# A change to a kernel

A Trainium2 kernel in raw Bass. Each change is traced through the code before it is run; then its result is given, and at the end why.

## The inputs

From the reference program:

~~~python
D_MODEL = 1024
BATCH = 1
SEQ = 512
DEPTH = 2
GRID_W = 64
CTX_LEN = 256
MLA_HEADS = 8
MLA_Q_LORA = 256
MLA_KV_LORA = 128
MLA_NOPE = 64
MLA_ROPE = 32
MLA_V = 64
ROPE_BASE = 10000.0
ATTN_QUERY_BLOCK = 128
FNET_GROUPS = 4
FNET_GROUP_DIM = 128
FNET_WIDTH = FNET_GROUPS * FNET_GROUP_DIM
NAT_HEADS = 8
NAT_HEAD_DIM = 64
NAT_WIDTH = NAT_HEADS * NAT_HEAD_DIM
NAT_WIN_H = 8
NAT_WIN_W = 16
N_BRANCHES = 3
IN_SIZES = (MLA_Q_LORA, MLA_KV_LORA, MLA_ROPE, FNET_WIDTH, NAT_WIDTH, NAT_WIDTH, NAT_WIDTH, N_BRANCHES * D_MODEL)
IN_DIM = sum(IN_SIZES)
N_GROUPS = 4
EXPERTS_PER_GROUP = 8
N_EXPERTS = N_GROUPS * EXPERTS_PER_GROUP
TOP_K = 2
D_EXPERT = 512
MOE_BLOCK = 128
LN_EPS = 1e-6
kernel_name = 'hybrid_mla_fnet_natten_hmoe_dit'
~~~

The reference program's inputs, by name, type and shape:

~~~text
x: float32 [1, 512, 1024]
c: float32 [1, 1024]
ctx: float32 [1, 256, 1024]
c_ctx: float32 [1024]
w_ada: float32 [2, 1024, 6144]
b_ada: float32 [2, 6144]
w_in: float32 [2, 1024, 5536]
b_in: float32 [2, 5536]
q_norm_g: float32 [2, 256]
kv_norm_g: float32 [2, 128]
w_uq: float32 [2, 256, 768]
w_uk: float32 [2, 128, 512]
w_uv: float32 [2, 128, 512]
rpb: float32 [2, 8, 15, 31]
w_o_mla: float32 [2, 512, 1024]
w_o_fnet: float32 [2, 512, 1024]
w_o_nat: float32 [2, 512, 1024]
w_out: float32 [2, 1024, 1024]
b_out: float32 [2, 1024]
ln1_g: float32 [2, 1024]
ln1_b: float32 [2, 1024]
w_rg: float32 [2, 1024, 4]
b_rg: float32 [2, 4]
w_re: float32 [2, 1024, 32]
b_re: float32 [2, 32]
w_gate_e: float32 [2, 32, 1024, 512]
w_up_e: float32 [2, 32, 1024, 512]
w_down_e: float32 [2, 32, 512, 1024]
ln2_g: float32 [2, 1024]
ln2_b: float32 [2, 1024]
~~~

## The kernel

This version passes the check below. Parts that the changes do not touch are left out, as marked.

~~~python
from contextlib import ExitStack
import numpy as np
import concourse.bass as bass
from concourse import mybir
F32 = mybir.dt.float32
I32 = mybir.dt.int32
F32R = mybir.dt.float32r
BF16 = mybir.dt.bfloat16
U32 = mybir.dt.uint32
ALU = mybir.AluOpType
ACT = mybir.ActivationFunctionType
AX_X = mybir.AxisListType.X
P = 128
D = 1024
DEPTH = 2
SEQ, CTX = 512, 256
TOK = SEQ + CTX
NTILES = TOK // P
CTX_TILES = CTX // P
KD = D // P
GRID_W = 64
ROWS = SEQ // GRID_W
# ... lines 23 to 35 left out
FE = 512
# ... lines 37 to 41 left out
NX = 21
RAW = 8
# ... lines 44 to 48 left out
EPS = 1e-6
ALPHA = float((2 * DEPTH) ** 0.25)
# ... lines 51 to 64 left out
C_TOKF = C_PICK + 4
# ... lines 66 to 141 left out
    steps, last, i = [("rows", 0, 0)], [], 0
# ... lines 143 to 155 left out
        last, i = now, n
# ... lines 157 to 171 left out
def program(nc, a, out):
    cst_d, dft_d, tok_d, zero_d = a["cst"], a["dft"], a["tok"], a["zeros"]
    h_d = nc.dram_tensor("h_rows", [2 * TOK, D], F32, kind="Internal").ap()
    y_d = nc.dram_tensor("y_rows", [2 * TOK, D], F32, kind="Internal").ap()
    slot_d = [nc.dram_tensor(f"slot_tok{n}", [SLOTS, 1], I32, kind="Internal").ap() for n in range(DEPTH)]
    mod_ds = [nc.dram_tensor(f"mod_rows{n}", [96, P], F32, kind="Internal").ap() for n in range(DEPTH)]
    x_d = nc.dram_tensor("x_rows", [SEQ, D], F32, kind="Internal").ap()
    rpb_d = nc.dram_tensor("rpb_rows", [HEADS * 15, BCOL, RP], F32, kind="Internal").ap()
    rep_d = nc.dram_tensor("rpb_rep", [HEADS, ROWS, ROWS, BCOL * (RP - 1)], F32, kind="Internal").ap()
    with ExitStack() as ctx:
        def sb(name, shape, dt=F32):
            return ctx.enter_context(nc.sbuf_tensor(name, shape, dt))
        def sem(name):
            return ctx.enter_context(nc.semaphore(name))
# ... lines 186 to 198 left out
        x_sb = sb("x_sb", [P, NTILES, D])
# ... lines 200 to 209 left out
        mv = sb("mv", [P, NTILES, 2])
        rstd = sb("rstd", [P, NTILES])
        mv2 = sb("mv2", [P, NTILES, 2])
        rstd2 = sb("rstd2", [P, NTILES])
# ... lines 214 to 247 left out
        z2 = [ar(157, D), ar(161, D)]
# ... lines 249 to 264 left out
        KBIAS = (26, 104)
        bias = [ar3(kb, 2 * ROWS, 96) for kb in KBIAS]
# ... lines 267 to 292 left out
        rows = {n: ar(kb, D) for n, kb in (("ln_g", 92), ("ln_b", 96), ("bout", 100), ("ga0", 104), ("ga1", 108),
                                           ("sc0", 112), ("sc1", 116), ("sh0", 120), ("sh1", 124))}
        tt8, h8, hTt = [ar(32, D), ar(36, D)], [ar(40, D), ar(44, D), ar(144, D)], [ar3(136, KD, P), ar3(140, KD, P)]
        def whole(name, kb, off, shape):
            t = nc.alloc_sbuf_tensor_at(name, [P, int(np.prod(shape))], BF16, offset=arena_at + 1024 * kb + 4 * off)
# ... lines 298 to 303 stand in the diff
        half_row, cap_row, all_row, next_row, xs = [rk[:, 128 + 32 * k:160 + 32 * k] for k in range(5)]
        to_block, n5 = rk[0:NE, 288:303], rk[0:NE, 304:304 + MAXB]
        fixed_oh = rk[:, 312:336]
        fixed_base, fixed_part = [whole(f"fixed_named{off}", 152, off, (2, NTILES, FIXED // 2)) for off in (400, 416)]
# ... lines 308 to 313 left out
        em = whole("chosen", 128, 1408, (NTILES, NE))
        em_f = ar(128, 192, 1408).rearrange("p (a b) -> p a b", a=NTILES)
        raw = [ar3(16 * at, KD, 512) for at in RAW_AT]
        xb = [ar(136 + 4 * b, D) for b in range(2)]
# ... lines 318 to 320 left out
        yb = [ar(128 + 4 * b, D) for b in range(2)]
        share = [[ar(kb, P), ar(kb, P, P)] for kb in (152, 153, 154, 155, 165, 166)]
        wg, wu, wd = [[ar3(kb + 48 * n, *shape) for n in range(2)] for kb, shape in
                      ((0, (KD, FE)), (16, (KD, FE)), (32, (4, D)))]
        rows2 = {n: ar(112 + 4 * k, D) for k, n in enumerate(["ln_g", "ln_b", "gf0", "gf1"])}
        yg = [[ar(kb, D), ar(kb + 4, D)] for kb in (128, 136, 144, 80)]
        t12 = [ar(104, D), ar(108, D)]
# ... lines 328 to 346 left out
        stats_ready = sem("stats_ready")
# ... lines 348 to 365 left out
        hrow_ready = sem("hrow_ready")
        x_ready = sem("x_ready")
        h_out = [sem("h_out0"), sem("h_out1"), sem("h_out2")]
# ... lines 369 to 374 stand in the diff
        up_in = sem("up_weights_in")
        graw_in = [sem(f"graw_in{r}") for r in range(GRAW)]
        rows_got = [sem("rows_got0"), sem("rows_got1")]
# ... lines 378 to 384 left out
        extra = [{k: sem(f"x{n}_{k}") for k in
                  ("ids0", "ids1", "rows0", "rows1", "wg0", "wg1", "wu0", "wu1", "wd0", "wd1",
                   "pe", "dve", "act", "y", "y_out", "go")} for n in range(DEPTH)]
# ... lines 388 to 400 left out
        def qtiles(L):
            return list(range(NTILES)) if L < DEPTH - 1 else list(range(CTX_TILES, NTILES))
        def qblocks(L):
            return BLOCKS if L < DEPTH - 1 else BLOCKS[:1]
        def nat_schedule(L):
            items = [(hp, t) for hp in range(PAIRS) for t in qtiles(L)]
# ... lines 407 to 415 left out
        def schedule(L):
            items = [(h, t) for h in range(HEADS) for t in qtiles(L)]
            per, steps = len(qtiles(L)), [("head", 0)]
# ... lines 419 to 428 left out
        ITEMS = [HEADS * len(qtiles(L)) for L in range(DEPTH)]
        IB = [0, ITEMS[0]]
        def before(L):
            return sum(len(qtiles(k)) for k in range(L))
        def stored(L, b):
            return sum(32 for k in range(L) for n in range(len(qtiles(k))) if n % 3 == b)
# ... lines 435 to 440 stand in the diff
            return 2 * n + 2
        def first_norm(n):
            return 2 * n if n else 1
        def second_norm(L, n):
            return min(2 * n + 3, 2 * len(qtiles(L)))
        def merge_norm(L, n):
            return RB(L, "s12") + (first_norm(n) if L + 1 < DEPTH else n + 1)
        def next_norm(L, n):
            return RB(L, "s12") + second_norm(L, n)
        def NIB(L):
            return PAIRS * before(L)
        def ZB(L, stage):
            return 2 * NTILES * L + {"h1": 0, "cq": NTILES}[stage]
        def mod_jobs(L):
            own = [(L, j) for j in range(MOD_FIRST, MOD_CHUNKS)]
            nxt = [(L + 1, j) for j in range(MOD_FIRST) if L + 1 < DEPTH]
# ... lines 457 to 459 left out
        def MJ(L):
            return sum(len(mod_jobs(k)) for k in range(L))
        def GS(L):
            return sum(24 * len(qblocks(k)) for k in range(L))
        def PS(L):
            return sum(16 * len(qblocks(k)) for k in range(L))
# ... lines 466 to 476 left out
        def part_of(L, name, m=0):
# ... lines 478 to 481 left out
        CB = [5 * L for L in range(DEPTH)]
# ... lines 483 to 485 left out
        unit_at = {u: (n, k) for n, pack in enumerate(packs) for k, u in enumerate(pack)}
        def loads_of(n, L):
            per = [sum(len(packs[m]) for m in range(n % RAW, to, RAW)) for to in (len(packs), n + 1)]
            return 16 * (per[0] * L + per[1])
        products = [(part, i) for part, i, half in plan if part in ("gate", "up") and half == 0]
        nth = {u: n for n, u in enumerate(products)}
        MOD_AT = ("rows", 6, 0)
        def blocks_to(L, i):
            return sum(1 for k in range(NB) if k % 2 == i % 2) * L + i // 2 + 1
# ... lines 495 to 499 left out
        def _(pe):
# ... lines 501 to 524 left out
            def mix(L, n):
                pe.wait_ge(g_in[n], 32 * (1 + sum(n < len(qtiles(k)) for k in range(L))))
                if n >= 2:
                    pe.wait_ge(t_ready, before(L) + n - 1)
                for half in range(2):
                    for k in range(2):
                        last = pe.matmul(slot[n % 2][:, half * 512:(half + 1) * 512], share[n][k],
                                         yg[n % 4][k][:, half * 512:(half + 1) * 512], start=(k == 0), stop=(k == 1))
                last.then_inc(mixed, 1)
            def keep_clock(bank, count):
                for _ in range(count):
# ... lines 536 to 541 left out
            def modulation(L):
                if L == 0:
                    pe.wait_ge(cond_ready, 1)
                    base = len(vgroups)
                    def summed(n):
                        pe.wait_ge(vec_taken, base + n + 1)
# ... lines 548 to 621 left out
            for L in range(DEPTH):
                qt, qb = qtiles(L), qblocks(L)
# ... lines 624 to 645 left out
                for name, hi, blocks in (("f", f_hi, qb), ("nq", n_hi, qb)):
                    by_column(name, hi, blocks, True)
                    if name == "f":
# ... lines 649 to 661 left out
                        for g in range(GROUPS):
                            for o, nn in qb:
                                base, kt, low = (0, SEQ // P, nn // 2) if nn == SEQ else (SEQ // P * (SEQ + 1), CTX // P, nn // 2)
# ... lines 665 to 995 left out
                def rows_turned(i):
                    pe.wait_ge(rows_got[i % 2], 16 * blocks_to(L, i))
                    x = xb[i % 2].rearrange("p (q j) -> p j q", j=KD)
                    for half, (bank, groups) in enumerate(((vec, vgroups), (act, agroups))):
# ... lines 1000 to 1031 left out
                for step in plan:
                    part, i, half = step
                    if part == "rows":
# ... lines 1035 to 1045 left out
                    if step == MOD_AT and L + 1 < DEPTH:
# ... lines 1047 to 1050 left out
                count = pe.value_load(ctl[0:1, NX:NX + 1], min_val=0, max_val=NX)
                def extra_block(j, b, it):
                    with pe.If(count > j):
                        pe.wait_ge(X[f"rows{b}"], it * 16 + 16)
# ... lines 1055 to 1089 left out
                if L + 1 == DEPTH:
                    barrier("pe", pe)
        @block.vector
        def _(dve):
            st = {"v": 0, "s": 0, "c": 0}
            def link(ins):
                st["c"] += 1
                ins.then_inc(chain, 1)
                dve.wait_ge(chain, st["c"])
# ... lines 1099 to 1107 left out
            def moments(src, n, into):
                for k in range(2):
                    last = dve.bn_stats(stat[:, n, k, :], src[:, k * 512:(k + 1) * 512])
                link(last)
                return dve.bn_aggr(into[:, n, :], stat[:, n, :, :])
            def merge_first(L, n):
                t = qtiles(L)[n]
                c = 0 if t >= CTX_TILES else 1
                T = t12[n % 2]
                if n == 0:
                    dve.wait_ge(rows12_in, 96 + 64 * L)
                if n >= 2:
                    dve.wait_ge(x_ready, before(L) + n - 1)
# ... lines 1121 to 1133 stand in the diff
            def mod_begin(L):
                ps = take()
                dve.tensor_copy(bT[:, :], ps[:, 0:40]).then_inc(vec_taken, 1)
# ... lines 1137 to 1180 left out
            moments(x_sb[:, 0, :], 0, mv).then_inc(stats_ready, 1)
            moments(x_sb[:, 1, :], 1, mv).then_inc(stats_ready, 1)
            for t in range(2):
                dve.wait_ge(rstd_ready, t + 1)
                dve.tensor_scalar(z2[t], x_sb[:, t, :], mv[:, t, 0:1], rstd[:, t:t + 1],
                                  ALU.subtract, ALU.mult).then_inc(z_ready, 1)
            mod_chunk(MOD_FIRST - 1)
            mod_end(0)
            for L in range(DEPTH):
                qt, qb = qtiles(L), qblocks(L)
                wl = w_low[chunk_at(L, "nv") % 2]
                def lower(name, m, to, src, hi):
                    dve.wait_ge(w_upper, part_of(L, name, m) + 1)
                    dve.tensor_tensor(to, src, hi.bitcast(F32), ALU.subtract).then_inc(w_lower, 1)
# ... lines 1195 to 1197 left out
                def tile_lower(t):
                    dve.wait_ge(hT_split[0], NTILES * L + t + 1)
                    dve.tensor_tensor(low_tiles[:, t, :, :], h_row[t % 2],
                                      hT_hi[:, :, t * P:(t + 1) * P].bitcast(F32), ALU.subtract).then_inc(hT_split[1], 1)
# ... lines 1202 to 1210 left out
                def centred(t):
                    dve.wait_ge(rstd_ready, RB(L, "h1") + t + 1)
                    if t >= 2:
                        dve.wait_ge(groups_done, mark["z_used", L, t - 2, 1])
                    dve.tensor_scalar(z2[t % 2], x_sb[:, t, :], mv[:, t, 0:1], rstd[:, t:t + 1],
                                      ALU.subtract, ALU.mult).then_inc(z_ready, 1)
# ... lines 1217 to 1220 left out
                if L == 0:
# ... lines 1222 to 1224 left out
                    moments(x_sb[:, 2, :], 2, mv).then_inc(stats_ready, 1)
                    for t in range(2, NTILES):
                        if t + 1 < NTILES:
                            dve.wait_ge(x_in[t], 32)
                            moments(x_sb[:, t + 1, :], t + 1, mv).then_inc(stats_ready, 1)
# ... lines 1230 to 1233 left out
                else:
                    merge_first(L - 1, 0)
                    merge_first(L - 1, 1)
                    for t in range(NTILES):
                        merge_last(L - 1, t)
                        dve.wait_ge(x_ready, before(L - 1) + t + 1)
                        moments(x_sb[:, t, :], t, mv).then_inc(stats_ready, 1)
# ... lines 1241 to 1260 left out
                for m in range(4):
# ... lines 1262 to 1264 left out
                    if m == 0:
# ... lines 1266 to 1269 left out
                        dve.tensor_tensor(w_low[n][:, KD - 1, 0:LATENT], W[n][:, KD - 1, 0:LATENT],
                                          cq_last[:, 0, :].bitcast(F32), ALU.subtract).then_inc(w_lower, 1)
                dve.wait_ge(mla_in, 16 * NMLA * (L + 1))
                dve.wait_ge(groups_done, mark["dft_done", L])
                def normed(t):
                    dve.wait_ge(rstd_ready, RB(L, "cq") + t + 1)
# ... lines 1276 to 1279 left out
                def view(x, first, dims):
                    base = x[:, first:first + 1]
# ... lines 1282 to 1302 left out
                for t in range(NTILES):
# ... lines 1304 to 1318 left out
                    dve.tensor_scalar(mv[:, t, 1:2], mv2[:, t, 1:2], 1.0 / KV_LORA, EPS, ALU.mult, ALU.add
                                      ).then_inc(stats_ready, 1)
# ... lines 1321 to 1383 left out
                def gate_lower(u):
                    dve.wait_ge(w_upper, gate_part(L, u) + 1)
                    dve.tensor_tensor(gate_halves(u)[1], graw[u % GRAW], gate_halves(u)[0].bitcast(F32), ALU.subtract
                                      ).then_inc(w_lower, 1)
                def grid_attention():
                    nib = NIB(L)
                    for step in nat_schedule(L):
                        kind, i, hp, t = step
                        lt = t - CTX_TILES
                        if kind == "score":
                            if i % len(qt) == 0:
                                dve.wait_ge(bias_in[hp % 2], 128 * (PAIRS // 2 * L + hp // 2 + 1))
                            s = take_slot((nib + i) % 2)
                            for e in range(2):
# ... lines 1398 to 1401 left out
                                add = bias[hp % 2][:, ROWS * e:ROWS * e + ROWS, o:o + BCOL * n]
# ... lines 1403 to 1412 left out
                        if kind == "value":
# ... lines 1414 to 1423 left out
                            if i == PAIRS * len(qt) - 3:
# ... lines 1425 to 1430 left out
                def out_lower(b, k):
# ... lines 1432 to 1434 left out
                    dve.tensor_tensor(oT_lo[b % 2][:, k, used], oT[b][:, k, used],
                                      hT_tmp[k % 2][:, 0, used].bitcast(F32), ALU.subtract).then_inc(o_lower, 1)
# ... lines 1437 to 1439 left out
                for u in range(SLICES):
# ... lines 1441 to 1445 left out
                    for o, nn in qb:
                        ps = take()
                        dve.wait_ge(act_taken, gate_act[GS(L) + n])
                        dst = mT[:, mt, o:o + nn] if b == 0 else sg[n % 2][:, 0:nn]
                        dve.tensor_tensor(dst, ps[:, 0:nn], sg[n % 2][:, 0:nn], ALU.mult).then_inc(vec_taken, 1)
# ... lines 1451 to 1456 stand in the diff
                def residual(n):
                    t = qt[n]
                    c = 0 if t >= CTX_TILES else 1
                    T = tt8[n % 2]
# ... lines 1461 to 1463 left out
                    dve.tensor_tensor(T, s[:, :], rows["bout"], ALU.add).then_inc(slot_taken_v, 1)
                    dve.wait_ge(slot_taken_v, before(L) + n + 1)
                    link(dve.tensor_tensor(T, T, rows[f"ga{c}"], ALU.mult))
                    if t < CTX_TILES:
# ... lines 1468 to 1492 stand in the diff
                        dve.wait_ge(groups_done, mark["h8_used", L, n - 3])
                    dve.scalar_tensor_tensor(h8[n % 3], T, rstd2[:, t:t + 1], rows[f"sh{c}"], ALU.mult, ALU.add
# ... lines 1495 to 1561 left out
                link(dve.tensor_tensor(s1[4], top8[:, :, 1:2], top8[:, :, 0:1], ALU.subtract))
                dve.tensor_tensor(g, g, bc(s1[0], NG), ALU.subtract).then_inc(route_v, 1)
                base = cst[:, C_TOKF:C_TOKF + 2 * NTILES].rearrange("p (k a) -> p k a", k=2)[:, :, qt[0]:qt[0] + nq]
                fixed = fixed_oh[:, 0:2 * nq * (FIXED // 2)].rearrange("p (k a b) -> p k a b", k=2, a=nq)
                link(dve.tensor_tensor(fixed, oh[:, :, 0:nq, 0:FIXED:2], oh[:, :, 0:nq, 1:FIXED:2], ALU.add))
                for k in range(2):
                    dve.tensor_tensor(fixed_base[:, k, 0:nq, :], fixed[:, k], bc(base[:, k, :].unsqueeze(2), FIXED // 2), ALU.mult)
# ... lines 1569 to 1604 left out
                dve.tensor_tensor(xe[0:NE, 1:2], xe[0:NE, 2:3], ps[0:NE, 160:161], ALU.subtract).then_inc(vec_taken, 1)
# ... lines 1606 to 1635 left out
                def extra_lists():
# ... lines 1637 to 1643 left out
                    link(dve.tensor_tensor(xs, xs, all_row, ALU.subtract))
# ... lines 1645 to 1667 left out
                for step in plan:
                    part, i, half = step
                    if part == "rows" and i:
# ... lines 1671 to 1682 left out
                    if step == MOD_AT and L + 1 < DEPTH:
# ... lines 1684 to 1687 left out
                count = dve.value_load(ctl[0:1, NX:NX + 1], min_val=0, max_val=NX)
                def extra_block(j, b, it):
                    with dve.If(count > j):
# ... lines 1691 to 1707 left out
                for n in range(nq):
                    for k in range(2):
                        last = dve.tensor_scalar(share[n][k], ident, wtok[:, n, k:k + 1], None, ALU.mult)
                last.then_inc(share_ready, 1)
                if L + 1 == DEPTH:
# ... lines 1713 to 1720 left out
        def _(act):
# ... lines 1722 to 1729 left out
            for L in range(DEPTH):
                qt, qb = qtiles(L), qblocks(L)
# ... lines 1732 to 1743 left out
                def value_upper():
                    n = chunk_at(L, "nv")
                    act.wait_ge(w_full[n % 2], 16 * (n // 2 + 1))
                    for m in range(2):
                        ks = slice(4 * m, 4 * m + 4)
                        act.copy(nv_hi[:, ks, :], W[n % 2][:, ks, :]).then_inc(w_upper, 1)
                def centred(t):
# ... lines 1751 to 1760 stand in the diff
                    c = 0 if t >= CTX_TILES else 1
                    if t >= 2:
                        act.wait_ge(hT_split[1], NTILES * L + t - 1)
                    for half in range(2):
                        ps = take()
                        for q in range(4):
                            k = 4 * half + q
                            last = act.activation(h_row[t % 2][:, k, :], ps[:, q * P:(q + 1) * P], ACT.Identity,
                                                  bias=modT[:, c, k:k + 1], scale=modT[:, c, 8 + k:9 + k])
# ... lines 1770 to 1775 stand in the diff
                    upper_slice("f", m, f_hi)
                for c, (name, dst, blocks) in enumerate((("f", fT, qb), ("nq", nqT, qb), ("nk", nkT, BLOCKS))):
                    hi = f_hi if name == "f" else n_hi
                    for m in range(4):
                        for o, nn in blocks:
# ... lines 1781 to 1785 left out
                            for to, at, count in parts:
                                last = act.activation(dst[:, m, to:to + count], ps[:, at:at + count], ACT.Identity,
                                                      bias=bT[:, col:col + 1], scale=1.0)
# ... lines 1789 to 1791 left out
                        if name == "nk" and m:
# ... lines 1793 to 1795 left out
                            for t in (2 * m - 2, 2 * m - 1):
                                ps = take()
                                for k in range(3) if t in qt else (2,):
                                    last = act.activation(cnT[:, k, t * P:(t + 1) * P], ps[:, k * P:(k + 1) * P],
                                                          ACT.Copy, scale=gT[:, k:k + 1])
# ... lines 1801 to 1809 left out
                    if name == "f":
                        act.wait_ge(vec_taken, mark["nv_done", L])
                        for t in qt:
# ... lines 1813 to 1831 left out
                def latent_attention():
                    ib = IB[L]
                    for step in schedule(L):
# ... lines 1835 to 1841 left out
                        if kind == "score":
# ... lines 1843 to 1846 left out
                            act.activation(PR[i % 2][:, 0:nk], slot[(ib + i) % 2][:, 0:nk], ACT.Exp,
                                           bias=nmx[:, k:k + 1], scale=1.0, accum_out=rsum[:, k:k + 1]
# ... lines 1849 to 1865 left out
                def grid_attention():
                    nib = NIB(L)
                    for step in nat_schedule(L):
                        kind, i, hp, t = step
                        lt = t - CTX_TILES
                        if kind == "score":
                            nk = 512 if lt >= 0 else CTX
                            for e in range(2):
                                act.wait_ge(nat_max, 2 * (nib + i) + e + 1)
                                k = 2 * (i % 4) + e
                                act.activation(by_rows(PRn[i % 2][:, 512 * e:512 * e + nk]),
                                               slot[(nib + i) % 2][:, 512 * e:512 * e + nk].rearrange(
                                                   "p (r b j) -> p r b j", r=ROWS, j=BCOL), ACT.Exp,
                                               bias=nat_nmx[:, k:k + 1], scale=-1.0, accum_out=nat_sum[:, k:k + 1]
# ... lines 1880 to 1885 left out
                        if kind == "value":
# ... lines 1887 to 1890 left out
                            if i == PAIRS * len(qt) - 4:
# ... lines 1892 to 1909 left out
                for u in range(SLICES):
# ... lines 1911 to 1917 left out
                    for o, nn in qb:
# ... lines 1919 to 1922 left out
                        act.activation(sg[n % 2][:, 0:nn], ps[:, 0:nn], ACT.Sigmoid, bias=bT[:, col:col + 1],
                                       scale=1.0).then_inc(act_taken, 1)
                        if b == 0:
                            used.append((vec_taken, gate_vec[GS(L) + n]))
                        else:
# ... lines 1928 to 1933 stand in the diff
                        act.copy(hTt[n % 2][:, 4 * half:4 * half + 4, :].rearrange("p a b -> p (a b)"), ps[:, :]
                                 ).then_inc(act_taken, 1)
                def store_rows(n):
                    t = qt[n]
                    act.wait_ge(hrow_ready, before(L) + n + 1)
# ... lines 1939 to 1954 stand in the diff
                act.activation(rt[:, 0:nq, 12:13], rt[:, 0:nq, 12:13], ACT.Exp).then_inc(route_a, 1)
                for part, i, half in plan:
                    if part == "rows":
# ... lines 1958 to 1977 left out
                count = act.value_load(ctl[0:1, NX:NX + 1], min_val=0, max_val=NX)
                def extra_block(j, b, it):
                    with act.If(count > j):
# ... lines 1981 to 1988 left out
                if L + 1 == DEPTH:
                    barrier("act", act)
        @block.gpsimd
        def _(pool):
            st = {"r": 0, "p": 0, "sum": 0}
            nh = cst[:, C_NH:C_NH + 2]
            def link(ins):
# ... lines 1996 to 2005 stand in the diff
            pool.memset(rpb_z, NEG).then_inc(rpb_zero, 1)
            pool.wait_ge(consts_in, 16 * NCONST)
            for L in range(DEPTH):
                qt, qb = qtiles(L), qblocks(L)
                nq = len(qt)
# ... lines 2011 to 2017 left out
                def mod_quarter(n, q):
# ... lines 2019 to 2024 left out
                    src = a["w_ada"][of, 256 * q:256 * q + 256, j * 512:(j + 1) * 512]
                    pool.dma_start(ada[i % 6], src.rearrange("(k p) n -> p k n", p=P)).then_inc(ada_quarter[i % 6], 16)
# ... lines 2027 to 2036 left out
                def tile_lower(t):
# ... lines 2038 to 2040 left out
                    pool.tensor_tensor(low_tiles[:, t, :, :], h_row[t % 2],
                                       hT_hi[:, :, t * P:(t + 1) * P].bitcast(F32), ALU.subtract).then_inc(hT_split[1], 1)
                if L == 0:
                    for t in range(NTILES):
                        if t == 5:
# ... lines 2046 to 2053 stand in the diff
                        link(pool.tensor_scalar(tmp, mv[:, t, 1:2], EPS, None, ALU.add))
                        link(pool.tensor_tensor(rstd[:, t:t + 1], tmp, nh[:, 0:1], ALU.pow))
                        pool.tensor_scalar(nmr[:, t:t + 1], mv[:, t, 0:1], rstd[:, t:t + 1], -1.0, ALU.mult, ALU.mult
                                           ).then_inc(rstd_ready, 1)
                        st["r"] += 1
# ... lines 2059 to 2065 stand in the diff
                    for q in range(4):
                        if n < len(jobs) and not (n == 0 and q in early):
                            mod_quarter(n, q)
# ... lines 2069 to 2075 left out
                for t in range(NTILES):
                    pool.wait_ge(stats_ready, st["r"] + 1)
                    at = slice(0, 2) if t in qtiles(L) else slice(1, 2)
                    pool.tensor_tensor(rms[:, t, at], mv[:, t, at], nh[:, at], ALU.pow).then_inc(rstd_ready, 1)
# ... lines 2080 to 2088 left out
                for b in range(2):
                    if b == 1:
                        barrier("pool", pool)
                    w = bias[b]
# ... lines 2093 to 2096 left out
                for u in range(SLICES):
                    for o, nn in qb:
                        if u >= 8:
                            pool.wait_ge(vec_taken, gate_vec[GS(L) + n])
                            if st["sum"]:
                                pool.wait_ge(pool_sum, st["sum"])
                            dst = mT[:, u % 8, o:o + nn]
# ... lines 2104 to 2112 stand in the diff
                    return bass.IndirectOffsetOnAxis(ap=ap, axis=0)
                def rows_of(i):
                    if i >= 2:
# ... lines 2116 to 2134 left out
                if L + 1 < DEPTH:
# ... lines 2136 to 2141 left out
                for k in range(2):
                    for n, t in enumerate(qt):
# ... lines 2144 to 2148 left out
                for part, i, half in plan:
                    if part == "rows" and i + 2 < NB and i >= 2:
# ... lines 2151 to 2158 left out
                count = pool.value_load(ctl[0:1, NX:NX + 1], min_val=0, max_val=NX)
                def extra_block(j, b, it):
                    with pool.If(count > j):
# ... lines 2162 to 2165 left out
                        pool.indirect_dma_start(
                            out=xb[b], out_offset=None, in_=h_d[:, :],
                            in_offset=bass.IndirectOffsetOnAxis(ap=idx_x[:, b:b + 1], axis=0),
                            bounds_check=2 * TOK - 1, oob_is_err=False).then_inc(X[f"rows{b}"], 16)
# ... lines 2170 to 2181 left out
                if L + 1 == DEPTH:
                    for t in qt:
                        deviation(mv[:, t, 1:2], rstd[:, t:t + 1])
                    barrier("pool", pool)
        @block.sync
        def _(sp):
            st = {"chunk": 0}
            def load_chunk(src):
# ... lines 2190 to 2192 left out
                width = src.shape[1]
                sp.dma_start(W[n % 2][:, :, 0:width], src.rearrange("(k p) n -> p k n", p=P)
                             ).then_inc(w_full[n % 2], 16)
                st["chunk"] += 1
            def broadcast(dst, src):
                return sp.dma_start(dst, src.rearrange("(a n) -> a n", a=1).to_broadcast([P, src.shape[0]]))
# ... lines 2199 to 2216 left out
            def mod_rest(L):
                load_chunk(w_in[L, :, COL_NV:COL_NV + 512])
                if L == 0:
                    broadcast(bnv, b_in[L, COL_NV:COL_NV + 512]).then_inc(rows12_in, 16)
                    for b in range(GRID_W // BCOL):
                        sp.dma_start(x_sb[64 * (b % 2):64 * (b % 2) + 64, CTX_TILES + b // 2, :], grid_block(a["x"], b)
# ... lines 2223 to 2225 left out
            def load_ctx():
                sp.dma_start(x_sb[:, 0:CTX_TILES, :], a["ctx"].rearrange("b (t p) d -> p (b t) d", p=P)
# ... lines 2228 to 2233 left out
            def load_x():
                for b in range(GRID_W // BCOL):
                    sp.dma_start(x_sb[64 * (b % 2):64 * (b % 2) + 64, CTX_TILES + b // 2, :], grid_block(a["x"], b)
# ... lines 2237 to 2240 left out
            for L in range(DEPTH):
# ... lines 2242 to 2330 left out
                def mod_row(dst, v, part):
                    src = bass.AP(mod_ds[L].tensor, v * 6 * D + part * D, [[0, P], [1, D]])
                    return sp.dma_start(dst, src)
                broadcast(rows["bout"], a["b_out"][L]).then_inc(rows7_in, 16)
                for v_ in range(2):
                    mod_row(rows[f"ga{v_}"], v_, 2).then_inc(rows7_in, 16)
                if L == 0:
                    load_ctx()
                broadcast(rows["ln_g"], a["ln1_g"][L]).then_inc(rows8_in, 16)
                broadcast(rows["ln_b"], a["ln1_b"][L]).then_inc(rows8_in, 16)
                for v_ in range(2):
                    mod_row(rows[f"sc{v_}"], v_, 4).then_inc(rows8_in, 16)
                    mod_row(rows[f"sh{v_}"], v_, 3).then_inc(rows8_in, 16)
# ... lines 2344 to 2362 left out
                def load(n, k=0):
# ... lines 2364 to 2367 left out
                    rows = slice(None) if half is None else slice(4 * half, 4 * half + 4)
                    if part == "down":
                        src = wdf[bass.ds(at * FE + L * NE * FE, FE), :].rearrange("(p j) (h f) -> p (j h) f", j=4, h=2)
                    else:
                        w = wgf if part == "gate" else wuf
                        src = w[bass.ds(at * D + L * NE * D, D), :].rearrange("(p j) f -> p j f", j=KD)
                    dst = raw[n % RAW] if half is None else raw[n % RAW][:, 4 * k:4 * k + 4, :]
                    sp.dma_start(dst, src[:, rows, :]).then_inc(raw_in[n % RAW], 16)
# ... lines 2376 to 2388 left out
                sp.wait_ge(groups_done, mark["h8_used", L, len(qtiles(L)) - 1])
# ... lines 2390 to 2404 left out
                count = sp.value_load(ctl[0:1, NX:NX + 1], min_val=0, max_val=NX)
                high = max(range(RAW_AT.index(7), len(packs), RAW))
                sp.wait_ge(unit_used, mark["unit_used", L, high])
                broadcast(rows2["ln_g"], a["ln2_g"][L]).then_inc(rows12_in, 16)
                broadcast(rows2["ln_b"], a["ln2_b"][L]).then_inc(rows12_in, 16)
                for v_ in range(2):
                    mod_row(rows2[f"gf{v_}"], v_, 5).then_inc(rows12_in, 16)
# ... lines 2412 to 2437 left out
                sp.wait_ge(X["y_out"], count * 1 + 1)
# ... lines 2439 to 2476 left out
~~~

## The check

Each version is built for the chip and then run in the instruction-level simulator with its race detector on. The run must end, and the outputs must be finite and agree with the reference within bounds. A version can fail by a data race, a semaphore race, a deadlock, NaN or inf, wrong values, a read of memory that it has not written, or a refusal by the build. The simulator fills memory that was never written with NaN and refuses most reads of bytes that still belong to an earlier tile. The race detector takes semaphore waits and drains, with what follows from them, as order. Queue order serves between TensorE's matmuls and transposes, except in the row-tile case below; on another engine it does not order a compute instruction's write after an earlier compute instruction's read, whatever the distance. It also counts as data races, when nothing orders them, two engines on one PSUM bank and 32-partition quadrant, reads included; two matmuls from different row tiles of one tiling mode into one bank and quadrant; and two Pool instructions in which different Q7 cores both read or both write the same 16 partitions, the cores being counted from each operand's start partition. A wait on an engine's compute instruction covers its earlier compute instructions. Most reads of SBUF or PSUM bytes last written under another tensor's name are refused, padding included.

## Change 1, to the kernel above

~~~diff
--- before.py
+++ after.py
@@ -298,6 +298,7 @@
             if len(shape) == 2:
                 return t[:, :].rearrange("p (a b) -> p a b", a=shape[0])
             return t[:, :].rearrange("p (k a b) -> p k a b", k=shape[0], a=shape[1])
+        junk, merge_junk = whole("junk", 167, 0, (1, D))[:, 0, :], whole("merge_junk", 88, 0, (1, D))[:, 0, :]
         place = [whole(f"place{kb}", kb, 0, (NTILES, P)) for kb in (152, 162)]
         named_base, named_part = [whole(f"named{off}", 128, off, (2, NTILES, NE)) for off in (1664, 1856)]
         krow, ahead_of, of_rank, ktmp = [rk[0:NE, 32 * k:32 * k + 32] for k in range(4)]
@@ -369,6 +370,7 @@
         route_v, route_a = sem("route_v"), sem("route_a")
         scat, route_p = sem("scatter_done"), sem("route_place")
         slots_zero = sem("slots_zero")
+        means_ready, spread_ready = sem("means_ready"), sem("spread_ready")
         bars = {e: sem(f"phase_{e}") for e in ("pe", "dve", "act", "pool", "sp")}
         hT_split = [sem("hT_upper"), sem("hT_lower")]
         w_upper, w_lower = sem("w_upper"), sem("w_lower")
@@ -435,6 +437,13 @@
         def RB(L, stage):
             base = 2 * NTILES * L + 3 * before(L)
             return base + {"h1": 0, "cq": NTILES, "s8": 2 * NTILES, "s12": 2 * NTILES + 2 * len(qtiles(L))}[stage]
+        def sums_to(L, stage, n):
+            def projected(k):
+                return 2 * (len(qtiles(k)) - 1)
+            def merged(k):
+                return NTILES if k + 1 < DEPTH else 0
+            base = sum(projected(k) + merged(k) for k in range(L))
+            return base + (n if stage == "s8" else projected(L) + n)
         def out_norm(n):
             return 2 * n + 1
         def out_norm2(n):
@@ -1121,13 +1130,23 @@
                 dve.wait_ge(mixed, before(L) + n + 1)
                 dve.tensor_tensor(T, slot[n % 2][:, :], rows2[f"gf{c}"], ALU.mult).then_inc(t_ready, 1)
                 dve.wait_ge(t_ready, before(L) + n + 1)
-                link(dve.scalar_tensor_tensor(T, x_sb[:, t, :], ALPHA, T, ALU.mult, ALU.add))
-                moments(T, t, mv).then_inc(stats_ready, 1)
+                if L + 1 < DEPTH:
+                    dve.scalar_tensor_tensor(T, x_sb[:, t, :], ALPHA, T, ALU.mult, ALU.add, mv2[:, t, 0:1]
+                                             ).then_inc(stats_ready, 1)
+                else:
+                    link(dve.scalar_tensor_tensor(T, x_sb[:, t, :], ALPHA, T, ALU.mult, ALU.add))
+                    moments(T, t, mv).then_inc(stats_ready, 1)
             def merge_last(L, n):
                 t = qtiles(L)[n]
                 T = t12[n % 2]
-                dve.wait_ge(stats_ready, merge_norm(L, n))
-                link(dve.scalar_tensor_tensor(T, T, mv[:, t, 0:1], rows2["ln_g"], ALU.subtract, ALU.mult))
+                if L + 1 < DEPTH:
+                    dve.wait_ge(spread_ready, sums_to(L, "s12", n + 1))
+                else:
+                    dve.wait_ge(stats_ready, merge_norm(L, n))
+                if L + 1 < DEPTH:
+                    link(dve.scalar_tensor_tensor(T, T, mv2[:, t, 0:1], rows2["ln_g"], ALU.add, ALU.mult))
+                else:
+                    link(dve.scalar_tensor_tensor(T, T, mv[:, t, 0:1], rows2["ln_g"], ALU.subtract, ALU.mult))
                 dve.wait_ge(rstd_ready, merge_norm(L, n))
                 dve.scalar_tensor_tensor(x_sb[:, t, :], T, rstd[:, t:t + 1], rows2["ln_b"], ALU.mult, ALU.add
                                          ).then_inc(x_ready, 1)
@@ -1451,6 +1470,8 @@
                         n += 1
                 dve.wait_ge(rows7_in, 48 * (L + 1))
                 nq = len(qt)
+                def centred_by(n):
+                    return ALU.add if n < nq - 1 else ALU.subtract
                 def logits(n):
                     ps = take()
                     dve.tensor_tensor(lg[:, n, :], ps[:, 0:36], brow[:, :], ALU.add).then_inc(vec_taken, 1)
@@ -1468,25 +1489,39 @@
                         dve.wait_ge(x_in[0], 32)
                     else:
                         dve.wait_ge(x_in[t - 1], 64 if L == 0 else 96)
-                    link(dve.scalar_tensor_tensor(T, x_sb[:, t, :], ALPHA, T, ALU.mult, ALU.add))
-                    moments(T, t, mv).then_inc(stats_ready, 1)
+                    if n < nq - 1:
+                        dve.scalar_tensor_tensor(T, x_sb[:, t, :], ALPHA, T, ALU.mult, ALU.add, mv[:, t, 0:1]
+                                                 ).then_inc(stats_ready, 1)
+                    else:
+                        link(dve.scalar_tensor_tensor(T, x_sb[:, t, :], ALPHA, T, ALU.mult, ALU.add))
+                        moments(T, t, mv).then_inc(stats_ready, 1)
                 def affine(n):
                     t = qt[n]
                     T = tt8[n % 2]
                     if n == 0:
                         dve.wait_ge(rows8_in, 16 * NROWS8 * (L + 1))
-                    dve.wait_ge(stats_ready, RB(L, "s8") + out_norm(n))
-                    link(dve.scalar_tensor_tensor(T, T, mv[:, t, 0:1], rows["ln_g"], ALU.subtract, ALU.mult))
+                    if n < nq - 1:
+                        dve.wait_ge(spread_ready, sums_to(L, "s8", out_norm(n)))
+                    else:
+                        dve.wait_ge(stats_ready, RB(L, "s8") + out_norm(n))
+                    link(dve.scalar_tensor_tensor(T, T, mv[:, t, 0:1], rows["ln_g"], centred_by(n), ALU.mult))
                     dve.wait_ge(rstd_ready, RB(L, "s8") + out_norm(n))
-                    link(dve.scalar_tensor_tensor(x_sb[:, t, :], T, rstd[:, t:t + 1], rows["ln_b"], ALU.mult, ALU.add))
-                    moments(x_sb[:, t, :], t, mv2).then_inc(stats_ready, 1)
+                    if n < nq - 1:
+                        dve.scalar_tensor_tensor(x_sb[:, t, :], T, rstd[:, t:t + 1], rows["ln_b"], ALU.mult, ALU.add,
+                                                 mv2[:, t, 0:1]).then_inc(stats_ready, 1)
+                    else:
+                        link(dve.scalar_tensor_tensor(x_sb[:, t, :], T, rstd[:, t:t + 1], rows["ln_b"], ALU.mult, ALU.add))
+                        moments(x_sb[:, t, :], t, mv2).then_inc(stats_ready, 1)
                 def modulated(n):
                     t = qt[n]
                     c = 0 if t >= CTX_TILES else 1
                     T = tt8[n % 2]
-                    dve.wait_ge(stats_ready, RB(L, "s8") + out_norm2(n))
+                    if n < nq - 1:
+                        dve.wait_ge(spread_ready, sums_to(L, "s8", out_norm2(n)))
+                    else:
+                        dve.wait_ge(stats_ready, RB(L, "s8") + out_norm2(n))
                     link(dve.scalar_tensor_tensor(T, x_sb[:, t, :], mv2[:, t, 0:1], rows[f"sc{c}"],
-                                                  ALU.subtract, ALU.mult))
+                                                  centred_by(n), ALU.mult))
                     dve.wait_ge(rstd_ready, RB(L, "s8") + out_norm2(n))
                     if n >= 3:
                         dve.wait_ge(h_out[n % 3], stored(L, n % 3) + 32 * (n // 3))
@@ -1751,10 +1786,19 @@
                     act.wait_ge(rstd_ready, next_norm(L - 1, t))
                     act.activation(z2[t % 2], x_sb[:, t, :], ACT.Identity, bias=nmr[:, t:t + 1],
                                    scale=rstd[:, t:t + 1]).then_inc(z_ready, 1)
-                value_upper()
+                def merge_spread(t):
+                    act.wait_ge(stats_ready, merge_norm(L - 1, t))
+                    act.activation(mv2[:, t, 0:1], mv2[:, t, 0:1], ACT.Copy, scale=-1.0 / D).then_inc(means_ready, 1)
+                    act.wait_ge(means_ready, sums_to(L - 1, "s12", t + 1))
+                    act.activation(merge_junk, t12[t % 2], ACT.Square, bias=mv2[:, t, 0:1], scale=1.0,
+                                   accum_out=mv2[:, t, 1:2]).then_inc(spread_ready, 1)
                 if L == 0:
+                    value_upper()
                     act.wait_ge(mod_formed, 1)
                 else:
+                    merge_spread(0)
+                    merge_spread(1)
+                    value_upper()
                     act.wait_ge(vec_taken, mark["modT", L])
                     centred(0)
                 for t in range(NTILES):
@@ -1770,6 +1814,8 @@
                         last.then_inc(act_taken, 1)
                     act.wait_ge(act_taken, st["a"])
                     act.copy(hT_hi[:, :, t * P:(t + 1) * P], h_row[t % 2]).then_inc(hT_split[0], 1)
+                    if L and t + 2 < NTILES:
+                        merge_spread(t + 2)
                     if L and t + 1 < NTILES:
                         centred(t + 1)
                 for m in range(2):
@@ -1928,6 +1974,12 @@
                             k = sum(1 for x in used if x[0] is pool_sum)
                             used.append((pool_sum, PS(L) + k + 1))
                         n += 1
+                def spread(src, t, into, site, count):
+                    act.wait_ge(stats_ready, RB(L, "s8") + site)
+                    act.activation(into[:, t, 0:1], into[:, t, 0:1], ACT.Copy, scale=-1.0 / D).then_inc(means_ready, 1)
+                    act.wait_ge(means_ready, count)
+                    act.activation(junk, src, ACT.Square, bias=into[:, t, 0:1], scale=1.0, accum_out=into[:, t, 1:2]
+                                   ).then_inc(spread_ready, 1)
                 def router_rows(n):
                     for half in range(2):
                         ps = take()
@@ -1939,16 +1991,19 @@
                     for k in range(2):
                         act.dma_start(h_d[k * TOK + t * P:k * TOK + (t + 1) * P, :], h8[n % 3]).then_inc(h_out[n % 3], 16)
                 last = len(qt) - 1
-                for n in range(last - 1):
-                    if n >= 2:
-                        router_rows(n - 2)
-                    store_rows(n)
-                for n in range(last - 3, last - 1):
-                    router_rows(n)
-                store_rows(last - 1)
-                for n in range(last - 1, last + 1):
+                for n in range(last + 1):
+                    if n >= 3:
+                        router_rows(n - 3)
+                    if n < last:
+                        spread(tt8[n % 2], qt[n], mv, out_norm(n), sums_to(L, "s8", 2 * n + 1))
+                    if n:
+                        store_rows(n - 1)
+                    if n < last:
+                        spread(x_sb[:, qt[n], :], qt[n], mv2, out_norm2(n), sums_to(L, "s8", 2 * n + 2))
+                for n in range(last - 2, last):
                     router_rows(n)
                 store_rows(last)
+                router_rows(last)
                 act.wait_ge(route_v, 3 * L + 2)
                 nq = len(qt)
                 act.activation(lg[:, 0:nq, 0:NG], lg[:, 0:nq, 0:NG], ACT.Exp)
@@ -1996,10 +2051,14 @@
                 st["p"] += 1
                 ins.then_inc(pchain, 1)
                 pool.wait_ge(pchain, st["p"])
-            def deviation(var, dst):
-                pool.wait_ge(stats_ready, st["r"] + 1)
+            def deviation(var, dst, spreads=0):
+                share = 1.0 / D if spreads else 1.0
+                if spreads:
+                    pool.wait_ge(spread_ready, spreads)
+                else:
+                    pool.wait_ge(stats_ready, st["r"] + 1)
                 tmp = ptmp[:, st["r"] % NTILES:st["r"] % NTILES + 1]
-                link(pool.tensor_scalar(tmp, var, EPS, None, ALU.add))
+                link(pool.tensor_scalar(tmp, var, share, EPS, ALU.mult, ALU.add))
                 pool.tensor_tensor(dst, tmp, nh[:, 0:1], ALU.pow).then_inc(rstd_ready, 1)
                 st["r"] += 1
             pool.memset(mod_sb, 0.0)
@@ -2046,8 +2105,8 @@
                             early_quarters()
                         deviation(mv[:, t, 1:2], rstd[:, t:t + 1])
                 else:
-                    deviation(mv[:, 0, 1:2], rstd[:, 0:1])
-                    deviation(mv[:, 1, 1:2], rstd[:, 1:2])
+                    deviation(mv2[:, 0, 1:2], rstd[:, 0:1], sums_to(L - 1, "s12", 1))
+                    deviation(mv2[:, 1, 1:2], rstd[:, 1:2], sums_to(L - 1, "s12", 2))
                     for t in range(NTILES):
                         pool.wait_ge(stats_ready, st["r"] + 1)
                         tmp = ptmp[:, st["r"] % NTILES:st["r"] % NTILES + 1]
@@ -2059,7 +2118,7 @@
                         if t:
                             tile_lower(t - 1)
                         if t + 2 < NTILES:
-                            deviation(mv[:, t + 2, 1:2], rstd[:, t + 2:t + 3])
+                            deviation(mv2[:, t + 2, 1:2], rstd[:, t + 2:t + 3], sums_to(L - 1, "s12", t + 3))
                     tile_lower(NTILES - 1)
                     early_quarters()
                 for n in range(len(jobs) + 1):
@@ -2104,9 +2163,10 @@
                             pool.tensor_tensor(dst, dst, sg[n % 2][:, 0:nn], ALU.add).then_inc(pool_sum, 1)
                             st["sum"] += 1
                         n += 1
-                for t in qt:
-                    deviation(mv[:, t, 1:2], rstd[:, t:t + 1])
-                    deviation(mv2[:, t, 1:2], rstd2[:, t:t + 1])
+                for n, t in enumerate(qt):
+                    by_act = t != qt[-1]
+                    deviation(mv[:, t, 1:2], rstd[:, t:t + 1], by_act and sums_to(L, "s8", 2 * n + 1))
+                    deviation(mv2[:, t, 1:2], rstd2[:, t:t + 1], by_act and sums_to(L, "s8", 2 * n + 2))
                 def names(i):
                     at = order[i][0]
                     ap = ids[:, at:at + 1] if isinstance(at, int) else ids_next[:, at[1]:at[1] + 1]
~~~

### Trace

1. The hunks in order.
- `junk` (bf16, 2 KiB at arena 167) and `merge_junk` (2 KiB at 88).
- Semaphores `means_ready`, `spread_ready`.
- `sums_to`, a cumulative count.
- DVE `merge_first`/`merge_last`: for L=0, the sum goes to `mv2[:, t, 0:1]` and the centring becomes an add.
- `centred_by`.
- DVE `residual`, `affine`, `modulated`: sums to `mv`/`mv2`, except at n = nq-1.
- ACT `merge_spread`, `value_upper` moved, and `merge_spread(t + 2)` in the tile loop.
- ACT `spread`, with a new order of `router_rows`, `store_rows` and spreads.
- Pool `deviation` gains `spreads` and a 1/D share; its callers change.

2. Arithmetic. `scalar_tensor_tensor(..., mv[:, t, 0:1])` leaves sum(T). ACT Copy with `scale=-1.0 / D` makes it -mean. Square with that bias sums (T-mean)² into column 1. Pool computes `var*share + EPS`, share 1/1024. DVE adds the negative mean: `centred_by(n)` gives `ALU.add` for n < nq-1. For n = nq-1, bn_aggr leaves +mean and variance, the op is subtract, and `by_act` is False, so share is 1.0. Are sign and share ever crossed? In the merge, `mv2` is used by DVE (add) and by Pool (`mv2[:, t, 1:2]` with spreads) together; for L=1 both stay on `mv`. They agree. Merge for L=0 has all six tiles, and `merge_spread` runs for 0, 1 and t+2 up to 5, so six as well.

3. Counts of `spread_ready`. L=0 s8: five tiles times two, 1 to 10. `sums_to(0,"s12",n)` = 10+n, 11 to 16. L=1 s8: base 10+6 = 16, so 17 to 22 for three tiles. ACT increments in that same order: (0,1),(0,2),(1,1)... through 10, then the merge 11 to 16 at the head of L=1, then 17 on. `means_ready` moves in step, once per spread. Both are raised by ACT alone, and a threshold is met by one increment only. Closed.

4. Counts of `stats_ready`. It still rises once at residual and once at affine: 2n+1, 2n+2. In the merge, first_norm is 1,2,4,6,8,10 and second_norm 3,5,7,9,11,12. The new instruction raises it once where `moments` did. Pool's `st["r"]` still rises per deviation, so the later `stats_ready` waits on `st["r"] + 1` keep their values: after the two first deviations r is base+2, and t=0 waits base+3, which is `moments` of tile 0. Closed.

5. Does dropping `link` leave a DVE read-after-write open? `residual(n)` writes T and the sum; `affine(n)` waits `spread_ready` at 2n+1, and ACT raised that only after `stats_ready` 2n+1. Likewise `modulated` reads `x_sb[:, t, :]` after `spread_ready` 2n+2, and `merge_last` reads T after 10+t+1. The Vector page of the Trainium skill says that DRAIN does not make such a read safe; here a semaphore path does, through ACT. `stats_ready` is attached to the instruction carrying the accumulator output, and ACT reads that output only after it.

6. ACT's own dependency: Copy writes the mean and Square reads it as bias. `act.wait_ge(means_ready, count)` stands between. For s8 tile 2 the count is 5 then 6, equal to the fifth and sixth Copy.

7. Is `junk` written twice with no order? Spread 2n+3 could begin before DVE has waited for 2n+2. But its Square waits for its own Copy's `means_ready`, and a wait on an engine's compute instruction covers its earlier compute instructions, hence the previous Square. The same wait orders `merge_junk`. Nothing reads either.

8. Overwrites after ACT's reads. `tt8[n % 2]` is read by Square 2n+1; `affine` rewrites it after that count. `x_sb[:, t, :]` is read by Square 2n+2, and `modulated(n)` waits for it before DVE goes on to the merge. `t12[t % 2]` is rewritten by `merge_last` after `spread_ready`. Pool reads column 1 and raises `rstd_ready`, for which DVE waits before that tile's statistics are reused. `mv2[:, t, 0:1]` was last read in `modulated` of layer 0, which is linked. No open pair.

9. Space and aliasing. `merge_junk` takes 88 to 90: `yg[3]` ends at 88, t12 is 104 to 112, `rows2` 112 to 128. `wd[1]` (80 to 96) and a raw slot also cover 88; the merge starts after `mixed`, which needs the gathered y rows, so expert work on them precedes. `junk` takes 167 to 169: `share` ends at 167, `z2` at 165, `place` at 163.5. Other occupants and the arena's end are left out. `whole` with shape (1, D) takes the two-dimensional branch, and `[:, 0, :]` gives [P, D]. A bf16 discard with an fp32 accumulator is legal for ACT.

10. Deadlock in the merge? ACT now does hi(t), `merge_spread(t + 2)`, `centred(t + 1)`. `merge_spread(t+2)` needs `stats_ready` at 2t+4, which is `merge_first(t+2)`. `centred(t+1)` already needed `rstd_ready` 2t+5, behind Pool's 2t+4, so that order is not new. New is that Pool's deviation t+2 needs ACT's hi(t). hi(t) needs `rstd_ready` 2t+3 (Pool's step before it) and `hT_split[1]` for tile t-2, done one Pool trip earlier. At t=0, Pool needs spreads 11 and 12, which ACT gives before `value_upper`. At t=3, Pool's deviation(5) needs hi(3), whose lower wait is tile 1, done in Pool trip 2. No cycle. Whether DVE lowers the value weights before `merge_first` in L=1 stands in lines left out; that would close a cycle with the moved `value_upper`.

11. Deadlock in s8? For last=5: n=0 spreads 1,2; n=1 spread 3, store 0, spread 4; n=3 router 0, spread 7, store 2, spread 8; n=5 router 2, store 4; then router 3, 4, store 5, router 5. `modulated(3)` waits for `h8_used` of 0, a PE transposition, and store 0, both earlier. `modulated(5)` waits for tile 2's, and store 2 came at n=3. At n=1, store 0 waits for `modulated(0)`, which needs spread 2, already issued. For L=1, last=3: router 0 at n=3, then 1, 2, store 3, router 3. Tiles keep their order in both sequences, so bank counts and `h_out` counts hold. Router m now comes after spread 2(m+2)+2; the placement of `logits` in DVE's stream is left out, and it would matter only if it stood before `affine(m+2)`.

12. Weighing. Counts, signs, shares and both self-waits agree. The riskiest new access is the repeated write of `junk` beside the in-place mean, closed by `act.wait_ge(means_ready, count)`. What remains is unseen: occupants of 167 to 169 and 88 to 90, and the DVE order around `logits` and the value weights. The printed lines show no fault, so the forecast is a pass, with deadlock the next likeliest.

Verdict before the run: it passes the check (chance of passing: 77 in 100).

### Result

The version passed the check. It also gave the right result on a Trainium2 chip.

## Why change 1 passed

A near version failed with a semaphore race:

~~~text
SemaphoreRace: DVE (I-14454) increments semaphore 131:stats_ready from 26 to 27 and is not ordered after Pool (I-19079)'s wait for it >= 26, which can be met by Activation (I-17332) (incremented it to 26) and also by this update: on hardware the wait may pass after either.
~~~

From that version to this one (the hunks that bear on the fault; 7 others are left out):

~~~diff
--- before.py
+++ after.py
@@ -371,5 +371,5 @@
         scat, route_p = sem("scatter_done"), sem("route_place")
         slots_zero = sem("slots_zero")
-        sums_ready, means_ready = sem("sums_ready"), sem("means_ready")
+        means_ready, spread_ready = sem("means_ready"), sem("spread_ready")
         bars = {e: sem(f"phase_{e}") for e in ("pe", "dve", "act", "pool", "sp")}
         hT_split = [sem("hT_upper"), sem("hT_lower")]
@@ -1133,5 +1133,5 @@
                 if L + 1 < DEPTH:
                     dve.scalar_tensor_tensor(T, x_sb[:, t, :], ALPHA, T, ALU.mult, ALU.add, mv2[:, t, 0:1]
-                                             ).then_inc(sums_ready, 1)
+                                             ).then_inc(stats_ready, 1)
                 else:
                     link(dve.scalar_tensor_tensor(T, x_sb[:, t, :], ALPHA, T, ALU.mult, ALU.add))
@@ -1140,5 +1140,8 @@
                 t = qtiles(L)[n]
                 T = t12[n % 2]
-                dve.wait_ge(stats_ready, merge_norm(L, n))
+                if L + 1 < DEPTH:
+                    dve.wait_ge(spread_ready, sums_to(L, "s12", n + 1))
+                else:
+                    dve.wait_ge(stats_ready, merge_norm(L, n))
                 if L + 1 < DEPTH:
                     link(dve.scalar_tensor_tensor(T, T, mv2[:, t, 0:1], rows2["ln_g"], ALU.add, ALU.mult))
@@ -1779,9 +1788,9 @@
                                    scale=rstd[:, t:t + 1]).then_inc(z_ready, 1)
                 def merge_spread(t):
-                    act.wait_ge(sums_ready, sums_to(L - 1, "s12", t + 1))
+                    act.wait_ge(stats_ready, merge_norm(L - 1, t))
                     act.activation(mv2[:, t, 0:1], mv2[:, t, 0:1], ACT.Copy, scale=-1.0 / D).then_inc(means_ready, 1)
                     act.wait_ge(means_ready, sums_to(L - 1, "s12", t + 1))
                     act.activation(merge_junk, t12[t % 2], ACT.Square, bias=mv2[:, t, 0:1], scale=1.0,
-                                   accum_out=mv2[:, t, 1:2]).then_inc(stats_ready, 1)
+                                   accum_out=mv2[:, t, 1:2]).then_inc(spread_ready, 1)
                 if L == 0:
                     value_upper()
@@ -2043,6 +2052,10 @@
                 ins.then_inc(pchain, 1)
                 pool.wait_ge(pchain, st["p"])
-            def deviation(var, dst, share=1.0):
-                pool.wait_ge(stats_ready, st["r"] + 1)
+            def deviation(var, dst, spreads=0):
+                share = 1.0 / D if spreads else 1.0
+                if spreads:
+                    pool.wait_ge(spread_ready, spreads)
+                else:
+                    pool.wait_ge(stats_ready, st["r"] + 1)
                 tmp = ptmp[:, st["r"] % NTILES:st["r"] % NTILES + 1]
                 link(pool.tensor_scalar(tmp, var, share, EPS, ALU.mult, ALU.add))
@@ -2093,6 +2106,6 @@
                         deviation(mv[:, t, 1:2], rstd[:, t:t + 1])
                 else:
-                    deviation(mv2[:, 0, 1:2], rstd[:, 0:1], 1.0 / D)
-                    deviation(mv2[:, 1, 1:2], rstd[:, 1:2], 1.0 / D)
+                    deviation(mv2[:, 0, 1:2], rstd[:, 0:1], sums_to(L - 1, "s12", 1))
+                    deviation(mv2[:, 1, 1:2], rstd[:, 1:2], sums_to(L - 1, "s12", 2))
                     for t in range(NTILES):
                         pool.wait_ge(stats_ready, st["r"] + 1)
~~~

The easiest break is two engines raising one count. Here DVE raises `stats_ready` in every printed place, and ACT's Square raises its own count: `accum_out=mv2[:, t, 1:2]).then_inc(spread_ready, 1)`. Pool waits for that count by `pool.wait_ge(spread_ready, spreads)`. Each threshold then has one possible increment.

In the near version the merge's Squares raised `stats_ready` too, beside DVE's `moments`. Layer 0's merge starts from 24: tile 0's Square gives 25, tile 1's gives 26, and the `moments` of tile 0's merged row gives 27. Before that `moments`, `merge_last` waits only for 25 on `stats_ready` and `rstd_ready`. Nothing makes DVE wait for tile 1's Square or for Pool's wait for 26. The message names exactly that: Activation's step to 26, DVE's from 26 to 27, Pool's wait for 26. By these counts the instructions are tile 1's Square, tile 0's `moments` and `deviation(mv2[:, 1, 1:2], ...)`.

Had DVE come first, Pool could have read `mv2[:, 1, 1:2]` before its sum of squares was there (not run). The deciding rule is the message's: a wait must not be satisfiable by an increment that it does not count and that is ordered neither after the wait nor after the increments that it counts.

The trace in hindsight. The forecast was right. Step 3 decided most of it: "raised by ACT alone". Step 4 recounted `stats_ready` correctly but did not say that DVE alone raises it, and step 12 ranked the rewrite of `junk` above the shared count, which was the real risk.

Step 11 is false at its edge: "Router m now comes after spread 2(m+2)+2" holds only for m up to 2 in layer 0 and for m = 0 in layer 1. The last spreads there are the tenth and sixth of the layer, so the later routers have no such spread.

Steps 9, 10 and 11 rested partly on left-out lines. The pass settles that no deadlock follows from the moved `value_upper` or from `logits`, and that the simulator found no conflict on the two discard areas.

To carry over. When part of a statistic moves to another engine, list every engine that raises each semaphore and ask whether a later increment by one can stand in for an earlier one by the other. Correct totals do not answer that; a separate count per raising engine does.
